# A change to a kernel

A Trainium2 kernel in raw Bass. Each change is traced through the code before it is run; then its result is given, and at the end why.

## The inputs

From the reference program:

~~~python
D_MODEL = 1024
BATCH = 1
SEQ = 1024
DEPTH = 1
DEC_BATCH = 8
DEC_SEQ = 8
PAST_LEN = 512
PAGE_SIZE = 128
DIFF_HEADS = 8
DIFF_HEAD_DIM = 64
DIFF_V_DIM = 2 * DIFF_HEAD_DIM
ROT_DIM = DIFF_HEAD_DIM // 4
ROPE_THETA = 500000.0
Q_BLOCK = 128
RET_HEADS = 4
RET_KEY_DIM = 256
RET_VALUE_DIM = 512
RET_THETA = 10000.0
RET_CHUNK = 128
FFN_HIDDEN = ((8 * D_MODEL // 3 + 255) // 256) * 256
NORM_EPS = 1e-5
NEG_INF = -1e30
DIFF_QK_W = DIFF_HEADS * 2 * DIFF_HEAD_DIM
DIFF_V_W = DIFF_HEADS * DIFF_V_DIM
RET_QK_W = RET_HEADS * RET_KEY_DIM
RET_V_W = RET_HEADS * RET_VALUE_DIM
IN_WIDTHS = (DIFF_QK_W, DIFF_QK_W, DIFF_V_W, RET_QK_W, RET_QK_W, RET_V_W, RET_V_W, D_MODEL, D_MODEL)
IN_W = sum(IN_WIDTHS)
kernel_name = "hybrid_diffattn_retention_decode_step"
F32 = jnp.float32
_drawn_inputs = setup_inputs
def setup_inputs(seed: int = 0) -> dict:
    key = jax.random.key(seed)
    ks = jax.random.split(key, 24)
    n_pages = PAST_LEN // PAGE_SIZE
    n_used = DEC_BATCH * n_pages
    n_phys = n_used + n_used // 4
    page_table = jax.random.permutation(ks[0], n_phys)[:n_used].reshape(DEC_BATCH, n_pages).astype(jnp.int32)
    def nrm(k, shape, scale):
        return scale * jax.random.normal(k, shape, F32)
    return {
        "x_prompt": nrm(ks[1], (BATCH, SEQ, D_MODEL), 1.0),
        "x_sample": nrm(ks[2], (DEC_BATCH, DEC_SEQ, D_MODEL), 1.0),
        "cache_k": nrm(ks[3], (DEPTH, n_phys, PAGE_SIZE, DIFF_HEADS, 2, DIFF_HEAD_DIM), 1.0),
        "cache_v": nrm(ks[4], (DEPTH, n_phys, PAGE_SIZE, DIFF_HEADS, DIFF_V_DIM), 1.0),
        "state_ret": nrm(ks[5], (DEPTH, DEC_BATCH, RET_HEADS, RET_KEY_DIM, RET_VALUE_DIM), 0.5),
        "page_table": page_table,
        "norm_mix_g": 1.0 + nrm(ks[6], (DEPTH, D_MODEL), 0.02),
        "w_in": nrm(ks[7], (DEPTH, D_MODEL, IN_W), D_MODEL ** -0.5),
        "b_gate": nrm(ks[8], (DEPTH, 2 * D_MODEL), 0.02),
        "lambda_q1": nrm(ks[9], (DEPTH, DIFF_HEAD_DIM), 0.1),
        "lambda_k1": nrm(ks[10], (DEPTH, DIFF_HEAD_DIM), 0.1),
        "lambda_q2": nrm(ks[11], (DEPTH, DIFF_HEAD_DIM), 0.1),
        "lambda_k2": nrm(ks[12], (DEPTH, DIFF_HEAD_DIM), 0.1),
        "subln_g": 1.0 + nrm(ks[13], (DEPTH, DIFF_V_DIM), 0.02),
        "w_pa": nrm(ks[14], (DEPTH, DIFF_V_W, D_MODEL), DIFF_V_W ** -0.5),
        "w_pb": nrm(ks[15], (DEPTH, RET_V_W, D_MODEL), RET_V_W ** -0.5),
        "w_o": nrm(ks[16], (DEPTH, D_MODEL, D_MODEL), D_MODEL ** -0.5),
        "norm_ffn_g": 1.0 + nrm(ks[17], (DEPTH, D_MODEL), 0.02),
        "w_gu": nrm(ks[18], (DEPTH, D_MODEL, 2 * FFN_HIDDEN), D_MODEL ** -0.5),
        "w_down": nrm(ks[19], (DEPTH, FFN_HIDDEN, D_MODEL), FFN_HIDDEN ** -0.5),
        "norm_final_g": 1.0 + nrm(ks[20], (D_MODEL,), 0.02),
    }
def setup_inputs(seed=0):
    import zlib
    import numpy as np
    out = dict(_drawn_inputs(seed))
    spreads = {}
    factors = {'b_gate': 8.0,
     'lambda_q1': 8.0,
     'lambda_k1': 8.0,
     'subln_g': 6.538,
     'norm_ffn_g': 4.284,
     'norm_final_g': 2.957}
    for name, (base, spread) in spreads.items():
        noise = np.random.default_rng([zlib.crc32(name.encode()), seed]).standard_normal(out[name].shape)
        drawn = base * np.exp(spread * noise) if base else spread * noise
        out[name] = __import__('jax').numpy.asarray(drawn.astype(out[name].dtype))
    for name, factor in factors.items():
        out[name] = (out[name] * factor).astype(out[name].dtype)
    return out
~~~

## The kernel

This version passes the check below. Parts that the changes do not touch are left out, as marked.

~~~python
import math
from contextlib import ExitStack
import numpy as np
import concourse.bass as bass
from concourse import mybir
F = mybir.dt.float32
R = mybir.dt.float32r
I32 = mybir.dt.int32
BF = mybir.dt.bfloat16
ALU = mybir.AluOpType
ACT = mybir.ActivationFunctionType
AX = mybir.AxisListType
D = 1024
TP = 1024
# ... lines 15 to 17 left out
NT = TP // 128 + 1
SAMPLE = NT - 1
KD = D // 128
# ... lines 21 to 23 left out
DH, DHD, DV = 8, 64, 128
# ... lines 25 to 31 left out
WN = 512
N_TM = 14
N_FM = 8
N_GU = FFN // 256
DOWN_K = [8, 8, 6]
CHUNKS = [(0, 384), (384, 384), (768, 320)]
RING = 6
# ... lines 39 to 45 left out
W_GU = W_O + 2
W_DN = W_GU + N_GU
# ... lines 48 to 58 left out
def v_names(n):
    return V_LAST if n == PAIRS - 1 else V_STEPS[plain(n)]
def s_names(n):
    return S_LAST if n == PAIRS - 1 else S_STEPS[plain(n)]
def pair_bank(n, block, c):
    if n == PAIRS - 1:
        return 4 + 2 * c + block if c < 2 else block
    return RING + c if n == 0 and block == 0 and c < 2 else 3 * block + c
def plain(n):
    return n < FRONT or n == PAIRS - 1
# ... lines 69 to 85 stand in the diff
    return TS if t == SAMPLE else 128
def banks_before(w):
    n = 0
# ... lines 89 to 109 left out
def hybrid_layer(nc, x_prompt, x_sample, cache_k, cache_v, state_ret, page_table, norm_mix_g, w_in, b_gate,
                 lambda_q1, lambda_k1, lambda_q2, lambda_k2, subln_g, w_pa, w_pb, w_o, norm_ffn_g, w_gu,
                 w_down, norm_final_g, c_ident, c_rope_diff, c_rope_ret, c_causal, c_comb,
# ... lines 113 to 115 left out
    sb = lambda name, shape, dt=F, st=ctx: st.enter_context(nc.sbuf_tensor(name, shape, dt))
    sem = lambda name: ctx.enter_context(nc.semaphore(name))
    proj = nc.dram_tensor("proj", [T, PW], F).ap()
    gates = nc.dram_tensor("gates", [4 * D, T], F).ap()
    a_t = nc.dram_tensor("a_t", [D, T], F).ap()
    r_t = nc.dram_tensor("r_t", [2 * D, T], F).ap()
    h_t = nc.dram_tensor("h_t", [FFN, T], F).ap()
    ident = sb("ident", [128, 128])
    gain = sb("gain", [128, T])
    rope_diff = sb("rope_diff", [128, NT, 2, 16])
    stage = [sb(f"stage{h}", [128, KD // 2, WN]) for h in range(2)]
    w_h = [sb(f"w_h{s}", [128, KD, WN], R) for s in range(2)]
    w_l = [sb(f"w_l{s}", [128, KD, WN], R) for s in range(2)]
# ... lines 129 to 149 left out
    def activations(n, st):
        return (sb(f"xt_h{n}", [128, KD, T], R, st), sb(f"xt_l{n}", [128, KD, T], R, st),
                sb(f"xs_hl{n}", [128, KD, 128], R, st), sb(f"acc{n}", [128, NT * D], F, st))
    st = ExitStack()
    xt_h1, xt_l1, xs_hl1, acc1 = activations(1, st)
# ... lines 155 to 161 left out
    psum = ctx.enter_context(nc.psum_tensor("psum", [128, 8, 512], F))
    stage_loaded = [sem("stage_loaded0"), sem("stage_loaded1")]
    ones_set = sem("ones_set")
# ... lines 165 to 167 left out
    w_high = sem("w_high")
# ... lines 169 to 174 left out
    ident_loaded = sem("ident_loaded")
    gain_loaded = sem("gain_loaded")
    dve_step = sem("dve_step")
    norm_sems = {n: {k: sem(f"{k}_{n}") for k in ("squares", "variance", "deviation", "scaled", "high")
                     if (n, k) != ("final", "high")} for n in ("mix", "ffn", "final")}
# ... lines 180 to 187 left out
    def w_source(w):
# ... lines 189 to 198 left out
        k0 = sum(DOWN_K[:chunk])
        return w_down[0].rearrange("(k p) n -> p k n", p=128)[:, k0:k0 + DOWN_K[chunk], n * WN:(n + 1) * WN]
    def load_half(sp, src, h, nk=KD):
        lo, hi = 4 * h, min(4 * h + 4, nk)
        mid = (lo + hi) // 2
        for a, b in ((lo, mid), (mid, hi)):
            sp.dma_start(stage[h][:, a - lo:b - lo, :], src[:, a:b, :]).then_inc(stage_loaded[h], 16)
    def load_w_half(sp, w, h):
        if w == W_DN:
# ... lines 208 to 213 stand in the diff
            load_w_half(sp, w, h)
    def load_w_in(sp, i, w):
        col = i * (2 * WN) + w * WN
        src = w_in[0].rearrange("(k p) n -> p k n", p=128)[:, :, bass.ds(col, WN)]
        for h in range(2):
            sp.wait_ge(w_split, i * 4 + (PIECES + 2 * (w - 1) + h + 1))
            load_half(sp, src, h)
    def load_pair(sp, n):
        if n < 2:
            sp.wait_ge(w_split, PIECES + 2 * W_GU)
# ... lines 224 to 226 left out
        for h in range(2):
            for u in range(2):
                sp.dma_start(stage[h][:, :, 256 * u + 128 * (n % 2):256 * u + 128 * (n % 2) + 128],
                             src[:, 4 * h:4 * h + 4, u * FFN + n * 128:u * FFN + (n + 1) * 128]).then_inc(
                                 stage_loaded[n % 2], 16)
    def gpsimd_program(pool):
        def split(w, s, nk=KD, used=None, beat=None, done=None, no=None, loaded=None):
# ... lines 234 to 237 left out
            no, loaded = (w, w * 32) if no is None else (no, loaded)
            for h in range(2):
# ... lines 240 to 242 left out
                for a, b in pairs:
                    src = stage[h][:, a - lo:b - lo, :]
                    if beat is not None:
                        pool.wait_ge(mix_ready, beat + (8 * h + a - lo) * 13 // 16 + 1)
                    last = nc.gpsimd.tensor_tensor(w_h[s][:, a:b, :], src, one.unsqueeze(1).to_broadcast([128, b - a, WN]),
                                                   ALU.mult)
                last.then_inc(w_high, 1)
                pool.wait_ge(w_high, no * 2 + (PIECES + h + 1))
                for a, b in pairs:
                    if beat is not None:
                        pool.wait_ge(mix_ready, beat + (8 * h + 4 + a - lo) * 13 // 16 + 1)
                    last = nc.gpsimd.tensor_tensor(w_l[s][:, a:b, :], stage[h][:, a - lo:b - lo, :],
                                                   w_h[s][:, a:b, :].bitcast(F), ALU.subtract)
                last.then_inc(w_split, 1)
        nc.gpsimd.memset(ones[:, :], 1.0).then_inc(ones_set, 1)
        nc.gpsimd.memset(exponent[:, :], -0.5).then_inc(ones_set, 1)
# ... lines 259 to 264 stand in the diff
        first_low(0)
        pool.wait_ge(mix_free, 2 + 2 * (NT - 1))
        first_low(1)
        def split_loop(w0, n):
# ... lines 269 to 273 left out
            with pool.Fori(0, n) as i:
                split(i * 2 + w0, w0 % 2, used=i * step + banks_before(w0 - 1))
                split(i * 2 + (w0 + 1), (w0 + 1) % 2, used=i * step + banks_before(w0))
        split_loop(2, 4)
        for w in range(W_VR, W_FM + 2):
            i = w - W_VR - 1
            split(w, w % 2, used=banks_before(w - 1), beat=max(0, 16 * i - 2) if 0 <= i < 4 else None)
        split_loop(16, 4)
        for w in range(W_PB, W_GU):
            split(w, w % 2, used=banks_before(w - 1))
        for n in range(PAIRS):
            for name in OPERANDS[plain(n)]:
                o = operand(n, name)
                pool.wait_ge(op_high, o + 1)
                nc.gpsimd.tensor_tensor(op_l(o), op_source(n, name), op_h(o).bitcast(F), ALU.subtract).then_inc(op_split, 1)
        for w in range(W_DN, N_W):
            first = {W_DN: operand(PAIRS - 1), W_DN + 1: N_OPERANDS}
            split(w, w % 2, W_NK[w], used=None if w in first else banks_before(w - 1), done=first.get(w),
                  no=tile_no(w), loaded=32 * W_GU + 64 * N_GU + 32 * (w - W_DN))
    def norm_no(tag, t):
        return LAST_ORDER.index(t) if tag == "final" else t
# ... lines 295 to 318 left out
    norm_banks = {"mix": (mix_full, mix_free, lambda g: RING + g % 2), "ffn": (bank_full, bank_free, lambda g: g % RING)}
    def scaled_rows(tag, t):
        p = rows(t)
        return x_rows[0:p, t, :] if tag == "mix" else edge[0:p, t % 2 * D:(t % 2 + 1) * D]
    def dve_scale_tile(dve, tag, src, t, place=None):
        p, s = rows(t), norm_sems[tag]
        if place is not None and t >= 2:
            dve.wait_ge(bank_full, place(1) + 1)
        nc.vector.scalar_tensor_tensor(scaled_rows(tag, t), src[0:p, t, :], rstd[0:p, t:t + 1], gain[0:p, 0:D], ALU.mult,
                                       ALU.mult).then_inc(s["scaled"], 1)
    def pe_norm_tile(pe, tag, t, place):
        p, (full, free, bank) = rows(t), norm_banks[tag]
        pe.wait_ge(norm_sems[tag]["scaled"], t + 1)
        for b in range(2):
            g = place(b)
            pe.wait_ge(free, g + 1)
            for k in range(4):
                last = nc.tensor.transpose(psum[:, bank(g), 128 * k:128 * k + p],
                                           scaled_rows(tag, t)[:, (4 * b + k) * 128:(4 * b + k + 1) * 128], ident[0:p, 0:p])
# ... lines 338 to 345 stand in the diff
                nc.scalar.copy(xs[:, 4 * b:4 * b + 4, 0:TS], transposed(tag, g, t))
            nc.scalar.copy(xh[:, 4 * b:4 * b + 4, t * 128:t * 128 + rows(t)],
                           transposed(tag, g, t)).then_inc(norm_sems[tag]["high"], 1)
    def dve_low_tile(dve, tag, t, place, xh, xl, xs):
        for b in range(2):
            g = place(b)
            dve.wait_ge(norm_sems[tag]["high"], 2 * t + b + 1)
            ks = slice(4 * b, 4 * b + 4)
            high = xh[:, ks, t * 128:t * 128 + rows(t)].bitcast(F)
            if t == SAMPLE:
                nc.vector.tensor_tensor(xs[:, ks, TS:2 * TS], transposed(tag, g, t), high, ALU.subtract)
            nc.vector.tensor_tensor(xl[:, ks, t * 128:t * 128 + rows(t)], transposed(tag, g, t), high,
                                    ALU.subtract).then_inc(norm_banks[tag][1], 1)
    def pe_token_tile(pe, xh, xl, xs, s, split, g, nk=KD, ready=None, ahead=None, behind=None, steps=None, pieces=False,
                      inside=None):
        for t, ks in steps or [(t, range(nk)) for t in range(NT)]:
            count, bank = g(t)
            if ks[0] == 0:
                if ahead is not None:
                    ahead(t)
                pe.wait_ge(bank_free, count + 1)
# ... lines 367 to 373 stand in the diff
                    pe.wait_ge(*state)
                at = slice(t * 128, t * 128 + 128)
                if t == SAMPLE:
                    passes = ((xs[:, k, :], w_h), (xs[:, k, :], w_l))
                else:
                    passes = ((xh[:, k, at], w_h), (xl[:, k, at], w_h), (xh[:, k, at], w_l))
                for n, (x, w) in enumerate(passes):
                    last = nc.tensor.matmul(psum[:, bank, :], x, w[s][:, k, :], start=k == 0 and n == 0,
                                            stop=k == nk - 1 and n == len(passes) - 1)
            if ks[-1] == nk - 1:
                last.then_inc(bank_full, 1)
                if behind is not None:
                    behind(t)
    def pe_feature_tile(pe, xh, xl, s, split, g, order=range(4), free=None, ready=None, beside=None):
        for j, m in enumerate(order):
# ... lines 389 to 392 left out
            for k in range(KD):
                if beside is not None:
                    beside(j, k)
                if j == 0 and k % 4 == 0:
                    pe.wait_ge(w_split, split + k // 4)
                if j == 0 and ready is not None:
                    pe.wait_ge(*ready(k))
                for n, (w, x) in enumerate(((w_h, xh), (w_h, xl), (w_l, xh))):
# ... lines 401 to 408 left out
    def sp_load_gain(sp, g):
        sp.dma_start(gain[:, 0:D], g.partition_broadcast(128)).then_inc(gain_loaded, 16)
# ... lines 411 to 413 left out
    def token_rows(x, xs, t):
        return x[0, t * 128:(t + 1) * 128, :] if t < SAMPLE else xs.rearrange("b t d -> (b t) d")
    def sp_project(sp):
# ... lines 417 to 425 stand in the diff
        load_w(sp, 1)
        sp.dma_start(rope_diff[:, :, :, :], c_rope_diff).then_inc(const_loaded, 16)
        sp_att_constants(sp)
# ... lines 429 to 445 left out
        def tiles(first, n, rotate, roped_before):
            with sp.Fori(first, first + n) as i:
                for j in range(2):
                    for t in range(NT):
                        if rotate:
                            store(i, j, t, (i - first) * (2 * NT) + (roped_before + NT * j + t + 1), None)
                        elif t == SAMPLE:
# ... lines 453 to 466 left out
    G_TM = 0
    def pe_project(pe):
        pe.wait_ge(ident_loaded, 16)
        pe_norm_tile(pe, "mix", 0, lambda b: b)
        def token_tiles(i, **more):
            for j in range(2):
                pe_token_tile(pe, xt_h1, xt_l1, xs_hl1, j, i * 4 + (PIECES + 2 * j + 1),
# ... lines 474 to 480 stand in the diff
            token_tiles(i)
        pe_kr_decode(pe)
        pe_vr_attention(pe)
        pe_gates(pe)
    def act_project(act):
        def first_high(w, ks):
            for k in ks:
                act.wait_ge(stage_loaded[k // 4], 32 * (w + 1))
                nc.scalar.copy(w_h[w][:, k, :], stage[k // 4][:, k % 4, :]).then_inc(w_high, 1)
# ... lines 490 to 506 stand in the diff
        act_att_constants(act)
        with act.Fori(0, W_KR // 2) as i:
            for u in range(2 * NT):
                t, g = u % NT, G_TM + u
# ... lines 511 to 513 left out
                nc.scalar.copy(slot, psum[0:rows(t), g % RING, :]).then_inc(raw_ready, 1)
                if t == SAMPLE:
                    act.wait_ge(raw_ready, i * (2 * NT) + (u + 1))
                    nc.scalar.copy(edge[0:TS, 2560:3072], psum[TS:2 * TS, g % RING, :]).then_inc(half_ready, 1)
# ... lines 518 to 526 left out
    def dve_project(dve):
        dve.sem_inc(bank_free, RING)
        dve.sem_inc(mix_free, 2)
# ... lines 530 to 540 stand in the diff
        dve.wait_ge(const_loaded, 32)
        def combine(i, u, n_half):
            p = edge[0:TS, u % 3 * WN:(u % 3 + 1) * WN]
# ... lines 544 to 580 left out
    NQ = TP // 128
    STEPS = DH * NQ
# ... lines 583 to 593 left out
    mix = att_view(TP)
# ... lines 595 to 613 left out
    x_full = sem("x_full")
# ... lines 615 to 627 left out
    X_AT = {}
# ... lines 629 to 635 left out
    X_LAST = ("O", 2 * DH - 1)
    X_ORDER = [("K", 0), ("Q", 0)] + [X_AT[n] for n in range(STEPS) if n in X_AT] + [X_LAST]
    X_LOADS = [x for x in X_ORDER if x[0] != "O"]
    def x_index(x):
        return X_ORDER.index(x)
# ... lines 641 to 646 left out
    def unit_beat(u):
# ... lines 648 to 650 left out
        for n in range(STEPS):
            done += sum(groups_in(n))
            if 8 * u + 8 <= done:
                return n
        return STEPS
    assert AHEAD + sum(sum(groups_in(n)) for n in range(STEPS)) + TAIL == N_GROUPS
    UNITS_OF = {n: [u for u in range(VR_UNITS) if unit_beat(u) == n] for n in range(-1, STEPS + 1)}
# ... lines 658 to 666 left out
    def sp_load_qk(sp, m):
        kind, half = X_LOADS[m]
        if m >= 2:
            sp.wait_ge(x_full, x_index(X_LOADS[m - 2]) + 1)
# ... lines 671 to 675 left out
    def sp_vr_attention(sp):
# ... lines 677 to 701 left out
        for n in range(STEPS):
# ... lines 703 to 709 left out
            if j in m_at and 4 * h + m_at[j] < len(X_LOADS):
# ... lines 711 to 720 left out
                sp.dma_start(a_t.rearrange("(h e) n -> e h n", e=DV)[:, :, TP:T], o_square).then_inc(s_a_stored, 16)
                sp_load_v(sp, 2)
            if n % 16 in (8, 14):
# ... lines 724 to 729 stand in the diff
                if n == STEPS - 2 and u % NT == SAMPLE or n >= STEPS - 1:
                    store_unit(u)
# ... lines 732 to 738 stand in the diff
        kind, half = x
        if x != X_LAST:
            pe.wait_ge(x_read, x_index(x))
# ... lines 742 to 744 left out
        else:
            m = X_LOADS.index(x)
            pe.wait_ge(qk_loaded[m % 2], 16 * (m // 2 + 1))
            blocks = qk_in[m % 2]
        for b in range(4):
            last = nc.tensor.transpose(psum[:, x_bank(x), b * 128:(b + 1) * 128], blocks[:, b, :], ident[:, :])
        last.then_inc(x_full, 1)
    def pe_vr_attention(pe):
# ... lines 753 to 756 left out
        def scores(n):
            h, qb = divmod(n, NQ)
            c1 = 2 * h + (1 if qb >= 4 else 0)
            for x in (("K", c1), ("Q", c1)):
                pe.wait_ge(x_read, x_index(x) + 1)
# ... lines 762 to 775 left out
        def transposes(n):
            qb = n % NQ
            pe.wait_ge(out_read, n)
            if n - 1 in X_AT:
                pe.wait_ge(x_read, x_index(X_AT[n - 1]) + 1)
            pe.wait_ge(mix_ready, n + 1)
            for b in range(qb + 1):
                last = nc.tensor.transpose(psum[:, TB + b // 4, b % 4 * 128:b % 4 * 128 + 128],
                                           mix[:, b * 128:(b + 1) * 128], ident[:, :])
# ... lines 785 to 806 left out
        for n in range(STEPS):
            before, behind = groups_in(n)
            if n + 1 < STEPS:
# ... lines 810 to 817 left out
    def act_vr_attention(act):
# ... lines 819 to 826 left out
        def keys(x):
            act.wait_ge(x_full, x_index(x) + 1)
            nc.scalar.copy(k_t[x[1] % 3], psum[:, XB, :]).then_inc(x_read, 1)
        def out_rows(n):
            qb, half = n % NQ, n // 4
            act.wait_ge(out_full, n + 1)
            if n % 4 == 0 and half >= 2:
                act.wait_ge(x_full, x_index(("O", half - 2)) + 1)
# ... lines 835 to 867 left out
    def act_att_constants(act):
        act.wait_ge(att_const, 96)
        nc.scalar.copy(causal_b, causal).then_inc(mask_ready, 1)
        nc.scalar.copy(ident_b, ident[:, :]).then_inc(mask_ready, 1)
# ... lines 872 to 885 left out
    def dve_vr_attention(dve):
# ... lines 887 to 905 left out
        def queries(x):
            dve.wait_ge(x_full, x_index(x) + 1)
            nc.vector.tensor_scalar(q_t[x[1] % 2], psum[:, XB, :], DHD ** -0.5, None, ALU.mult).then_inc(x_read, 1)
        def outputs(x):
            half = x[1]
            dve.wait_ge(x_full, x_index(x) + 1)
# ... lines 912 to 914 left out
            dve.wait_ge(x_read, x_index(x) + 1)
# ... lines 916 to 1030 left out
    def pe_token_groups(pe, w0):
        for u in range(VR_UNITS):
            w, t, g = w0 + u // NT, u % NT, NT * w0 + u
            if u >= 2 or w0 != W_KR:
                pe.wait_ge(bank_free, RING + g - 1)
# ... lines 1036 to 1131 left out
    def pe_kr_decode(pe):
# ... lines 1133 to 1193 left out
        pe.wait_ge(bank_free, RING + G_KR)
# ... lines 1195 to 1369 left out
    for half in ("high", "low"):
        sb(f"under_{half}", [128, KD * T], F, st)
    xs_flat = sb("xs_flat", [128, KD * 128], F, st)
# ... lines 1373 to 1404 left out
    n_loaded = sem("n_loaded")
# ... lines 1406 to 1434 left out
    def state_rows(x, i, b):
        return x[0, b, i, :, :].rearrange("(k p) e -> p k e", p=128)
    def gate_rows(x, i, n):
# ... lines 1438 to 1447 stand in the diff
    def sp_gates(sp):
        def wait_gates(i):
            for s in range(2):
# ... lines 1451 to 1501 left out
        def gate_steps():
            for row in range(ROWS):
                g, r = divmod(row, 4)
                i = row // 8
                for x in range(24):
# ... lines 1507 to 1532 left out
                        load_state(g + 1, 3)
                    if row % 8 == 5 and x == 9:
                        sp.wait_ge(n_stored, 16 * i)
# ... lines 1536 to 1541 stand in the diff
                        sp.dma_start(sample_rows(r_t, i), nr_gate).then_inc(n_stored, 16)
                    if (row, x) == (ROWS - 2, 23):
                        sp.wait_ge(s_a_stored, 16)
                        for j in range(3):
# ... lines 1546 to 1598 left out
            sp.wait_ge(gate_stored[s], 16 * (1 + ROWS // 2))
    def pe_gates(pe):
        def sample_piece(row, x):
# ... lines 1602 to 1608 stand in the diff
                        last = nc.tensor.transpose(psum[:, BN, (a + b) * TS:(a + b + 1) * TS],
                                                   src[:, b * 128:(b + 1) * 128], ident[0:TS, 0:TS])
                last.then_inc(nt_full, 1)
# ... lines 1612 to 1641 left out
            if (m, x) == (7, 4):
                pe.wait_ge(nn_ready, i + 1)
                pe.wait_ge(ns_ready, 2 * DB * (i + 1))
                for v in range(VT):
                    last = nc.tensor.transpose(psum[:, BN, v * 128:(v + 1) * 128], nr_rows[:, v * 128:(v + 1) * 128],
                                               ident[:, :])
                last.then_inc(nrr_full, 1)
        def last_row():
            row = ROWS - 1
            w, m, s = W_FM + row // 4, row % 4, row // 4 % 2
            for k in range(KD):
                for c, (a, width) in enumerate(CHUNKS):
# ... lines 1654 to 1656 left out
                    elif k == 0:
                        pe.wait_ge(bank_free, RING + G_FM + gate_holder(q) + 1)
                    sample_piece(row, 3 * k + c)
                    for n, (wt, x) in enumerate(((w_h, xt_h1), (w_h, xt_l1), (w_l, xt_h1))):
# ... lines 1661 to 1664 left out
                    elif c == 2:
                        last.then_inc(xt_free, 1)
                    yield
        def gate_groups():
            for q in range(3 * ROWS - 3):
                row, c = divmod(q, 3)
                w, m, s, (a, width) = W_FM + row // 4, row % 4, row // 4 % 2, CHUNKS[c]
                if q == 0:
                    pe.wait_ge(out_read, STEPS)
                elif q == 1:
                    pe.wait_ge(x_read, len(X_ORDER) - 1)
                else:
                    pe.wait_ge(bank_free, RING + G_FM + q - 1)
                for k in range(KD):
# ... lines 1679 to 1681 left out
                    for n, (wt, x) in enumerate(((w_h, xt_h1), (w_h, xt_l1), (w_l, xt_h1))):
# ... lines 1683 to 1692 left out
        def transposes(c):
            pe.wait_ge(rc_loaded, 32 * (c + 1))
            pe.wait_ge(pt_ready, c)
            for x, a in ((rq_in, 0), (rk_in, KT)):
                for k in range(KT):
                    last = nc.tensor.transpose(psum[:, BT, (a + k) * 128:(a + k + 1) * 128], x[:, k * 128:(k + 1) * 128],
                                               ident[:, :])
# ... lines 1700 to 1734 left out
        pe.wait_ge(x_read, len(X_ORDER))
# ... lines 1736 to 1758 left out
    def act_gates(act):
# ... lines 1760 to 1777 left out
        def unit(q):
# ... lines 1779 to 1792 left out
            else:
# ... lines 1794 to 1800 left out
                if c == 2:
                    act.wait_ge(bank_free, RING + G_FM + q + 1)
                    act.sem_inc(gate_ready, 1)
        def gate_steps():
            for row in range(ROWS):
                for x in range(24):
# ... lines 1807 to 1810 left out
                    if row == ROWS - 1 and x in HIGH_AT:
                        act_refill(act, 0, HIGH_AT.index(x))
# ... lines 1813 to 1857 left out
    def dve_gates(dve):
        def sample_piece(row, x):
            g, r = divmod(row, 4)
# ... lines 1861 to 1866 stand in the diff
                        last = nc.vector.tensor_tensor(
                            q_own[:, b, 4 * h:4 * h + 4, 8 * h:8 * h + 8],
                            nqk_t[:, b, 32 * h:32 * h + 32].rearrange("p (j t) -> p j t", t=DS),
# ... lines 1870 to 1916 left out
        def gate_steps():
            for row in range(ROWS):
                for x in range(24):
# ... lines 1920 to 1923 left out
                    if row == ROWS - 1 and x in LOW_AT:
                        dve_refill(dve, 0, LOW_AT.index(x))
# ... lines 1926 to 2061 left out
    v_done = sem("v_done")
# ... lines 2063 to 2086 left out
    def dve_refill(dve, q, k):
        n = q * KD + k
        dve.wait_ge(xh_ready, n + 1)
        if q < N_MERGE:
            nc.vector.tensor_tensor(xt_l2[:, k, :], refill_source(q, n), xt_h2[:, k, :].bitcast(F),
                                    ALU.subtract).then_inc(xt_ready, 1)
        else:
            nc.vector.tensor_tensor(xs_hl2[:, k, TS:2 * TS], m_t[:, k, TP:T], xs_hl2[:, k, 0:TS].bitcast(F), ALU.subtract)
            nc.vector.tensor_tensor(xt_l2[:, k, 0:TP], m_t[:, k, 0:TP], xt_h2[:, k, 0:TP].bitcast(F),
                                    ALU.subtract).then_inc(xt_ready, 1)
    def sp_finish(sp):
# ... lines 2098 to 2127 left out
        def store_h(n):
            sp.wait_ge(v_done, v_step(n, "h"))
# ... lines 2130 to 2179 left out
    def pe_finish(pe):
# ... lines 2181 to 2195 left out
        def plain_pair(n):
            for block, names in enumerate((("A11", "A12"), ("A21", "A22"))):
# ... lines 2198 to 2200 left out
                if n:
                    pe.wait_ge(v_done, v_step(n - 1, "g" if block == 0 and plain(n - 1) else "h" if plain(n - 1) else "c12"))
# ... lines 2203 to 2212 left out
        def product(n, name, x):
            o, no = operand(n, name), fast_no(n, name)
            if no >= 4:
                m, j = divmod(no - 4, 7)
                pe.wait_ge(v_done, v_step(FRONT + m, READ_BY[OPERANDS[False][j]]))
            elif no < 3:
                pe.wait_ge(v_done, v_step(FRONT - 1, "g" if no == 0 else "h"))
# ... lines 2220 to 2247 left out
        def first_gate():
            pe.wait_ge(bank_free, RING + o1_place("N", 2, 1) + 1)
            piece(0, 0, 0, range(KD))
            behind(NT)
            pe.wait_ge(bank_free, RING + o1_place("N", 5, 1) + 1)
# ... lines 2253 to 2255 left out
            pe.wait_ge(bank_free, RING + G_GU)
            for h in range(2):
                piece(0, 0, 2, range(4 * h, 4 * h + 4)).then_inc(op_done, 1)
        def last_pair(n):
            for c, read in enumerate(("u3", "u4", "c21")):
                pe.wait_ge(v_done, v_step(n - 1, read))
# ... lines 2262 to 2272 left out
        pe.wait_ge(v_done, v_step(PAIRS - 1, "g"))
        def last_pair_read(t):
            if t == 1:
                pe.wait_ge(v_done, v_step(PAIRS - 1, "h"))
# ... lines 2277 to 2282 left out
    def act_half(act, g, n):
        act.wait_ge(bank_full, g + 1)
        nc.scalar.copy(edge[0:TS, 2560:3072], psum[TS:2 * TS, g % RING, :]).then_inc(half_ready, 1)
        act.wait_ge(half_ready, n)
    def act_finish(act):
# ... lines 2288 to 2309 left out
        for t in range(NT + 2):
# ... lines 2311 to 2315 left out
            if t < NT:
                act.wait_ge(bank_free, RING + o1_place("O", t) + 1)
# ... lines 2318 to 2324 left out
        def plain_gate(n):
            act.wait_ge(op_done, operand(n, "A12") + 1)
            if n:
                act.wait_ge(v_done, v_step(n - 1, "h"))
# ... lines 2329 to 2331 left out
        def first_product(n):
            act.wait_ge(op_done, operand(n, "A11") + 1)
            act.wait_ge(v_done, v_step(n - 1, "h" if plain(n - 1) else "g2"))
            nc.scalar.copy(halves(part_a), both(n, "A11")).then_inc(s_done, 1)
        def fast_gate(n):
            act.wait_ge(v_done, v_step(n, "c11"))
            nc.scalar.activation(part_a, part_c(n), ACT.Sigmoid).then_inc(s_done, 1)
        def second_gate(n):
            act.wait_ge(v_done, v_step(n, "c12"))
# ... lines 2341 to 2365 left out
        act.wait_ge(v_done, v_step(PAIRS - 2, "h"))
# ... lines 2367 to 2371 left out
        for w in range(W_DN, N_W):
# ... lines 2373 to 2377 left out
            if w == N_W - 1:
                for t in range(NT - 2):
                    act.wait_ge(bank_free, RING + g + t + 1)
# ... lines 2381 to 2388 left out
        for t in LAST_ORDER[-2:]:
            act.wait_ge(bank_free, RING + dn_place(N_W - 1, t) + 1)
            act_square(act, "final", h_rows, t)
            act_deviation(act, "final", t)
    def dve_finish(dve):
        dve.wait_ge(state_stored, 16 * RH)
        for q in range(N_MERGE):
            for f in range(UNITS):
# ... lines 2397 to 2409 left out
                dve.wait_ge(bank_free, RING + G_M + 3 * (n + 1))
# ... lines 2411 to 2416 left out
        def add_rows(t, n, g, half):
# ... lines 2418 to 2423 left out
            nc.vector.tensor_tensor(h, h, psum[0:rows(t), g % RING, :], ALU.add).then_inc(bank_free, 1)
# ... lines 2425 to 2436 left out
        def sum_t(k):
# ... lines 2438 to 2451 left out
            nc.vector.tensor_tensor(t_sum(4, k), t_sum(2, k), t_sum(4, k), ALU.subtract).then_inc(t_step, 1)
# ... lines 2453 to 2457 left out
        def sum_weights(n):
# ... lines 2459 to 2466 left out
            nc.vector.tensor_tensor(a21, a11, a21, ALU.subtract).then_inc(sums_ready, 1)
        def last_sum(n):
# ... lines 2469 to 2471 left out
            nc.vector.tensor_tensor(a12, a12, s2_sum, ALU.subtract).then_inc(sums_ready, 1)
        def plain_steps(n, name):
            if name == "A12":
# ... lines 2475 to 2478 left out
                last.then_inc(v_done, 1)
            if name == "A22":
                dve.wait_ge(op_done, operand(n, "A22") + 1)
                dve.wait_ge(h_stored[n % 2], 16 * (1 + n // 2))
                dve.wait_ge(v_done, v_step(n, "g"))
# ... lines 2484 to 2487 left out
                last.then_inc(v_done, 1)
        def fast_steps(n, name):
            a, b, c, d = part_a, part_b, part_c(n), part_d(n)
            if name == "S2":
                dve.wait_ge(op_done, operand(n, "S2") + 1)
                dve.wait_ge(s_done, s_step(n, "p1"))
                dve.wait_ge(v_done, v_step(n - 1, "h"))
                nc.vector.tensor_tensor(halves(b), both(n, "S2"), halves(a), ALU.add).then_inc(v_done, 1)
            if name == "A12":
                dve.wait_ge(op_done, operand(n, "A12") + 1)
                dve.wait_ge(h_stored[n % 2], 16 * (1 + n // 2))
                nc.vector.tensor_tensor(halves(c), both(n, "A12"), halves(a), ALU.add).then_inc(v_done, 1)
                dve.wait_ge(s_done, s_step(n, "sig"))
                nc.vector.tensor_tensor(c, c, a, ALU.mult).then_inc(v_done, 1)
            if name == "S3":
                dve.wait_ge(op_done, operand(n, "S3") + 1)
                dve.wait_ge(v_done, v_step(n, "g"))
                nc.vector.tensor_tensor(halves(a), both(n, "S3"), halves(b), ALU.add).then_inc(v_done, 1)
            if name == "S1":
                dve.wait_ge(op_done, operand(n, "S1") + 1)
                dve.wait_ge(v_done, v_step(n, "u3"))
                nc.vector.tensor_tensor(halves(d), both(n, "S1"), halves(a), ALU.add).then_inc(v_done, 1)
                nc.vector.tensor_tensor(halves(b), both(n, "S1"), halves(b), ALU.add).then_inc(v_done, 1)
            if name == "A22":
                dve.wait_ge(op_done, operand(n, "A22") + 1)
                dve.wait_ge(v_done, v_step(n, "c22"))
                nc.vector.tensor_tensor(halves(a), halves(a), both(n, "A22"), ALU.subtract).then_inc(v_done, 1)
                dve.wait_ge(v_done, v_step(n, "c21"))
                nc.vector.tensor_tensor(c, c, a, ALU.mult).then_inc(v_done, 1)
            if name == "S4":
                dve.wait_ge(op_done, operand(n, "S4") + 1)
                dve.wait_ge(v_done, v_step(n, "u4"))
                nc.vector.tensor_tensor(halves(b), both(n, "S4"), halves(b), ALU.add).then_inc(v_done, 1)
                dve.wait_ge(s_done, s_step(n, "sig2"))
                nc.vector.tensor_tensor(b, b, a, ALU.mult).then_inc(v_done, 1)
                dve.wait_ge(v_done, v_step(n, "g2"))
                nc.vector.tensor_tensor(d, d, b, ALU.mult).then_inc(v_done, 1)
        for n in range(PAIRS - 1):
            for name in OPERANDS[plain(n)]:
# ... lines 2527 to 2532 left out
                place = (n, {"A12": "g", "A22": "h"}.get(name)) if plain(n) else None
                if place in T_LOW_AT:
                    low_t(T_LOW_AT[place])
                if place in T_SUM_AT:
                    sum_t(T_SUM_AT[place])
        def low(c, t):
            n, nk = c * NT + t, DOWN_K[c]
            dve.wait_ge(xh_ready, (N_MERGE + 1) * KD + n + 1)
            src = xin(n, nk * rows(t)).rearrange("p (k n) -> p k n", k=nk)
            if t == SAMPLE:
                dst, high = xs_hl2[:, 0:nk, TS:2 * TS], xs_hl2[:, 0:nk, 0:TS]
            else:
                dst, high = xt_l2[:, 0:nk, t * 128:(t + 1) * 128], xt_h2[:, 0:nk, t * 128:(t + 1) * 128]
            nc.vector.tensor_tensor(dst, src, high.bitcast(F), ALU.subtract).then_inc(xt_ready, 1)
# ... lines 2547 to 2549 left out
        for c, (a, width) in enumerate(CHUNKS):
            dve.wait_ge(s_done, s_step(n, S_LAST[c]))
            nc.vector.tensor_tensor(edge[:, a:a + width], psum[:, pair_bank(n, 0, c), 0:width], edge[:, a:a + width],
                                    ALU.mult).then_inc(v_done, 1)
            dve.wait_ge(op_done, operand(n) + (c + 1 if c < 2 else 4))
            dve.wait_ge(v_done, v_step(n, V_LAST[2 * c]))
            nc.vector.tensor_tensor(h[:, a:a + width], psum[:, pair_bank(n, 1, c), 0:width], edge[:, a:a + width],
                                    ALU.mult).then_inc(v_done, 1)
            if c < 2:
                for t in range(*DN_PART[c]):
                    low(0, t)
# ... lines 2561 to 2568 stand in the diff
                if n and c + 1 < len(DOWN_K):
                    low(c + 1, t)
                if w == N_W - 1:
# ... lines 2572 to 2601 left out
def tables():
# ... lines 2603 to 2641 left out
    return {"c_ident": np.eye(128, dtype=f), "c_rope_diff": rope_diff, "c_rope_ret": rope_ret,
            "c_causal": causal, "c_comb": comb,
            "c_ret": ret, "c_ret_new": ret_new, "c_ret_qdec": qdec}
_INS = ["x_prompt", "x_sample", "cache_k", "cache_v", "state_ret", "page_table", "norm_mix_g", "w_in", "b_gate",
# ... lines 2646 to 2663 left out
~~~

## The check

Each version is built for the chip and then run in the instruction-level simulator with its race detector on. The run must end, and the outputs must be finite and agree with the reference within bounds. A version can fail by a data race, a semaphore race, a deadlock, NaN or inf, wrong values, a read of memory that it has not written, or a refusal by the build. The simulator fills memory that was never written with NaN and refuses most reads of bytes that still belong to an earlier tile.

## Change 1, to the kernel above

~~~diff
--- before.py
+++ after.py
@@ -69,17 +69,20 @@
 def operand(n, name=None):
     return sum(len(OPERANDS[plain(m)]) for m in range(n)) + (OPERANDS[plain(n)].index(name) if name else 0)
 def v_step(n, name):
-    return sum(len(v_names(m)) for m in range(n)) + v_names(n).index(name) + 1
+    return len(BY_DVE) + sum(len(v_names(m)) for m in range(n)) + v_names(n).index(name) + 1
 def s_step(n, name):
     return sum(len(s_names(m)) for m in range(n)) + s_names(n).index(name) + 1
 N_OPERANDS = operand(PAIRS)
-DN_PART = [(0, 2), (2, 5), (5, NT)]
+DN_PART = [(0, 2), (2, 3), (3, NT)]
 LAST_ORDER = [*range(NT - 2), SAMPLE, NT - 2]
 def dn_place(w, t):
     return banks_before(w) + (LAST_ORDER.index(t) if w == N_W - 1 else t)
-PIECES = 2 * KD - 4
+BY_DVE = [5, 6, 7]
+PIECES = 2 * KD - len(BY_DVE) - 4
 def split_count(w, h):
-    return KD * w + 4 * (h + 1) if w < 2 else PIECES + 2 * w + h + 1
+    if w == 0:
+        return 4 * (h + 1) - (len(BY_DVE) if h else 0)
+    return KD - len(BY_DVE) + 4 * (h + 1) if w == 1 else PIECES + 2 * w + h + 1
 def tile_no(w):
     return w - N_GU if w >= W_DN else w
 def rows(t):
@@ -208,6 +211,8 @@
             sp.wait_ge(op_split, N_OPERANDS)
         elif w >= 1:
             sp.wait_ge(w_split, split_count(tile_no(w) - 1, h))
+            if (w, h) == (1, 1):
+                sp.wait_ge(v_done, len(BY_DVE))
         load_half(sp, w_source(w), h, W_NK[w])
     def load_w(sp, w):
         for h in range(2):
@@ -259,6 +264,8 @@
         pool.wait_ge(ones_set, 2)
         def first_low(w):
             for k in range(KD):
+                if w == 0 and k in BY_DVE:
+                    continue
                 pool.wait_ge(w_high, KD * w + k + 1)
                 nc.gpsimd.tensor_tensor(w_l[w][:, k, :], stage[k // 4][:, k % 4, :], w_h[w][:, k, :].bitcast(F),
                                         ALU.subtract).then_inc(w_split, 1)
@@ -338,8 +345,8 @@
             last.then_inc(full, 1)
     def transposed(tag, g, t):
         return psum[:, norm_banks[tag][2](g), :].rearrange("p (k n) -> p k n", k=4)[:, :, 0:rows(t)]
-    def act_high_tile(act, tag, t, place, xh, xs):
-        for b in range(2):
+    def act_high_tile(act, tag, t, place, xh, xs, bs=range(2)):
+        for b in bs:
             g = place(b)
             act.wait_ge(norm_banks[tag][0], g + 1)
             if t == SAMPLE:
@@ -367,7 +374,9 @@
             for k in ks:
                 if inside is not None and (t, k) in inside:
                     pe_norm_tile(pe, "mix", inside[t, k], lambda b: 2 * inside[t, k] + b)
-                if t == 0 and (pieces or k % 4 == 0):
+                if t == 0 and pieces and split == 1 and k in BY_DVE:
+                    pe.wait_ge(v_done, BY_DVE.index(k) + 1)
+                elif t == 0 and (pieces or k % 4 == 0):
                     pe.wait_ge(w_split, split + (k if pieces else k // 4))
                 state = ready(t, k) if ready is not None else None
                 if state is not None:
@@ -417,9 +426,9 @@
         def load_x(t):
             sp.dma_start(x_rows[0:rows(t), t, :], token_rows(x_prompt, x_sample, t)).then_inc(x_loaded[x_group(t)], 16)
         load_x(0)
+        sp_load_gain(sp, norm_mix_g[0])
+        sp.dma_start(ident[:, :], c_ident).then_inc(ident_loaded, 16)
         load_half(sp, w_source(0), 0)
-        sp.dma_start(ident[:, :], c_ident).then_inc(ident_loaded, 16)
-        sp_load_gain(sp, norm_mix_g[0])
         load_half(sp, w_source(0), 1)
         for t in range(1, NT):
             load_x(t)
@@ -474,7 +483,7 @@
                               lambda t: (i * (2 * NT) + (G_TM + NT * j + t), (G_TM + NT * j + t) % RING))
         inside = {(0, 7): 1, (1, 4): 2, (2, 2): 3, (2, 7): 4, (3, 4): 5, (4, 1): 6, (4, 6): 7, (5, 4): 8}
         for j in range(2):
-            pe_token_tile(pe, xt_h1, xt_l1, xs_hl1, j, KD * j + 1, lambda t: (G_TM + NT * j + t, (G_TM + NT * j + t) % RING),
+            pe_token_tile(pe, xt_h1, xt_l1, xs_hl1, j, (KD - len(BY_DVE)) * j + 1, lambda t: (G_TM + NT * j + t, (G_TM + NT * j + t) % RING),
                           ready=None if j else lambda t, k: (mix_free, 2 + 2 * t + k // 4 + 1) if k % 4 == 0 else None,
                           pieces=True, inside=None if j else inside)
         with pe.Fori(1, W_KR // 2) as i:
@@ -490,17 +499,23 @@
         def square(t):
             act.wait_ge(x_loaded[x_group(t)], X_GROUPS[x_group(t)] * 16)
             act_square(act, "mix", x_rows, t)
-        def high_tile(t):
-            act_high_tile(act, "mix", t, lambda b: 2 * t + b, xt_h1, xs_hl1)
+        def high_tile(t, bs=range(2)):
+            act_high_tile(act, "mix", t, lambda b: 2 * t + b, xt_h1, xs_hl1, bs)
         act.wait_ge(ones_set, 2)
         nc.scalar.activation(rstd[:, 0:1], ones[:, :], ACT.Sqrt)
         square(0)
         act_deviation(act, "mix", 0)
-        first_high(0, range(KD))
+        high_tile(0, [0])
+        first_high(0, [0])
+        high_tile(0, [1])
+        first_high(0, range(1, KD))
         for t in range(1, NT):
-            high_tile(t - 1)
+            if t == 2:
+                high_tile(t - 1)
             square(t)
             act_deviation(act, "mix", t)
+            if t > 2:
+                high_tile(t - 1)
             if 4 <= t < 8:
                 first_high(1, [2 * (t - 4), 2 * (t - 4) + 1])
         high_tile(NT - 1)
@@ -530,11 +545,18 @@
         def low_tile(t):
             dve_low_tile(dve, "mix", t, lambda b: 2 * t + b, xt_h1, xt_l1, xs_hl1)
         for t in range(NT):
-            if t:
+            if 1 <= t <= 2:
                 low_tile(t - 1)
+            if t == 1:
+                for k in BY_DVE:
+                    dve.wait_ge(w_high, k + 1)
+                    nc.vector.tensor_tensor(w_l[0][:, k, :], stage[1][:, k - 4, :], w_h[0][:, k, :].bitcast(F),
+                                            ALU.subtract).then_inc(v_done, 1)
             dve_rstd(dve, "mix", t)
             if t == 0:
                 dve.wait_ge(gain_loaded, 16)
+            if t > 2:
+                low_tile(t - 1)
             dve_scale_tile(dve, "mix", x_rows, t)
         dve_att_constants(dve)
         low_tile(NT - 1)
@@ -724,6 +746,9 @@
                 load_w_half(sp, W_VR + n // 16 + 2, 0 if n % 16 == 8 else 1)
             if n % 3 == 2 and n // 3 < 2 * NT:
                 copy_rows(n // 3)
+            if n == STEPS - 3:
+                sp.wait_ge(x_full, x_index(X_LOADS[-1]) + 1)
+                sp_load_qk_inputs(sp, 0)
         store_half(2 * DH - 2)
         for n in (STEPS - 2, STEPS - 1, STEPS):
             for u in UNITS_OF[n]:
@@ -732,7 +757,7 @@
         for s in range(3):
             sp.wait_ge(stored[s], 16 * (1 + (W_VR + 1) * NT // 3))
         sp.wait_ge(out_read, STEPS)
-        sp.wait_ge(x_full, len(X_ORDER) - 1)
+        sp.wait_ge(n_loaded, 32)
         sp_load_inputs(sp, 0)
         store_half(2 * DH - 1)
     def pe_turn(pe, x):
@@ -1438,10 +1463,11 @@
         return x[i * RV:(i + 1) * RV, n * 128:(n + 1) * 128].rearrange("(b e) n -> e b n", e=128)
     def sample_rows(x, i):
         return x[i * RV:(i + 1) * RV, TP:T].rearrange("(b e) n -> e b n", e=128)
-    def sp_load_inputs(sp, i):
+    def sp_load_qk_inputs(sp, i):
         sp.wait_ge(ns_ready, 2 * DB * i)
         for x, col in ((nq_in, QR), (nk_in, KR)):
             sp.dma_start(x, proj[TP:T, i * RK + col:(i + 1) * RK + col]).then_inc(n_loaded, 16)
+    def sp_load_inputs(sp, i):
         sp.dma_start(n_decay, c_ret_new[i]).then_inc(n_loaded, 16)
         sp.dma_start(n_qdec, c_ret_qdec[i]).then_inc(n_loaded, 16)
         sp.dma_start(nv_in, proj[TP:T, i * RV + VR:(i + 1) * RV + VR]).then_inc(n_loaded, 16)
@@ -1536,6 +1562,7 @@
                         wait_gates(i)
                         sp.dma_start(nr_gate, sample_rows(gates, i)).then_inc(ng_loaded, 16)
                     if row % 8 == 7 and x == 3 and i + 1 < RH:
+                        sp_load_qk_inputs(sp, i + 1)
                         sp_load_inputs(sp, i + 1)
                     if row % 8 == 7 and x == 11:
                         sp.wait_ge(n_ready, i + 1)
@@ -1602,7 +1629,7 @@
             g, r = divmod(row, 4)
             i, m = divmod(row, 8)
             if (m, x) == (0, 12):
-                pe.wait_ge(n_loaded, 80 * (i + 1))
+                pe.wait_ge(n_loaded, 80 * (i + 1) if i else 32)
                 pe.wait_ge(n_ready, i)
                 for src, a in ((nq_in, 0), (nk_in, KT)):
                     for b in range(KT):
@@ -1861,6 +1888,7 @@
             i, m = divmod(row, 8)
             if (m, x) == (0, 16):
                 dve.wait_ge(nt_read, i + 1)
+                dve.wait_ge(n_loaded, 80 * (i + 1))
                 dve.wait_ge(nr_full, 2 * i)
                 for b in range(KT):
                     for h in range(2):
@@ -2561,8 +2589,8 @@
         for w in range(W_DN, N_W):
             c, n = divmod(w - W_DN, 2)
             for t in LAST_ORDER if w == N_W - 1 else range(NT):
-                if c == 0 and n == 0 and t + 5 < NT:
-                    low(0, t + 5)
+                if c == 0 and n == 0 and t + 3 < NT:
+                    low(0, t + 3)
                 if w == W_DN:
                     dve.wait_ge(x_loaded[x_group(t)], 3 * X_GROUPS[x_group(t)] * 16)
                 add_rows(t, n, dn_place(w, t), N_TM + 3 + w - W_DN)
~~~

### Trace

1. Hunks.
- `v_step` gains an offset of 3. `DN_PART` becomes (0,2), (2,3), (3,9). `PIECES` goes 12 → 9, and `split_count` is rewritten.
- `load_w_half`: a `v_done` wait for (1,1), before `stage[1]` is reloaded.
- `first_low` skips k = 5, 6, 7 of tile 0.
- `act_high_tile` takes `bs`.
- `pe_token_tile` waits on `v_done` for those k.
- `sp_project`: DMA order.
- `pe_project`: split base 8j+1 → 5j+1.
- `act_project`, `dve_project`: reordered; VectorE now writes `w_l[0][:, 5:8]`.
- `sp_vr_attention`: `nq_in`/`nk_in` loaded at n = 61; the `x_full` wait moves; new `n_loaded` ≥ 32 wait.
- `sp_load_inputs` is split in two; the waits on `n_loaded` change on TensorE and VectorE.
- `dve_finish`: `low(0, t + 3)`.

2. `w_split` counts. GpSimd gives 5 increments for tile 0 (k 0–4) and 8 for tile 1, 13 in all. `split_count` gives (0,0) = 4, (0,1) = 5, (1,0) = 9, (1,1) = 13 and (2,0) = 9+4+1 = 14, which matches. TensorE with split = 1 waits 1..5 for k 0–4. With split = 6 it waits 6..13, and `split == 1` is false there. The Fori at i = 1, j = 0 waits 4+9+1 = 14. `load_w_in` at i = 0, w = 2, h = 0 waits 9+2+1 = 12. Is that too low for `stage[0]`? Its readers finish at count 9; h = 1 waits 13. Before the change the values were 15 and 16 against a total of 16, so both shift by 3.

3. `w_high` shares `PIECES`. `split` has `pool.wait_ge(w_high, no * 2 + (PIECES + h + 1))`. ScalarE's `first_high` still increments `w_high` for every k of both tiles, 16 in all; the diff calls `first_high(0, [0])` and `first_high(0, range(1, KD))`.
- Before: w = 2, h = 0 waited 4+12+1 = 17, which is 16 plus GpSimd's own high write.
- Now: 4+9+1 = 14, and 15 for h = 1.
- `first_low(1)` has already waited `w_high` ≥ 16, so both waits are met before the high write has completed.
- In general the wait is 2 * no + h + 10, while the write it should follow brings the count to 2 * no + h + 13. The guard is three short for every tile from 2 on.

4. What that wait orders. The high write is `nc.gpsimd.tensor_tensor(w_h[s][:, a:b, :], src, one...)`. The next instruction, `nc.gpsimd.tensor_tensor(w_l[s][:, a:b, :], stage[h]..., w_h[s][:, a:b, :].bitcast(F), ALU.subtract)`, reads those bytes. With `beat` None for w = 2, nothing else stands between them. The Trainium skill, GPSIMD Engine Reference, states that completion gates only what waits on the instruction's semaphore and does not hold back the next Pool instruction. Its measured stale read is for partitions another core wrote. Here each core rereads its own partitions, so the values may come out right. No semaphore now links this write to its read, though, and the passing code spent an exact wait on it. Lines 240 to 242 are left out, and they come before the high write, so they cannot supply the order. This is an unordered read-after-write on `w_h[0][:, 0:4]` at tile 2, present on every schedule.

5. Is it instead an ambiguous wait? The value 14 is reached by ScalarE's increments alone, and GpSimd observed 16 earlier. The wait is stale, not contested, so the fault shows on the memory.

6. The new VectorE lows. They read `stage[1][:, k-4]` and `w_h[0][:, k]` after `w_high` ≥ k+1. ScalarE increments in order k = 0..7, each after `stage_loaded[k // 4]` ≥ 32, so both reads are ordered. All operands are SBUF starting at partition 0, and `low` already writes float32r on VectorE. The reload of `stage[1]` waits `w_split` ≥ 5 (k = 4, GpSimd) and `v_done` ≥ 3, and through those waits ScalarE's copies k 4–7 are done as well. All later `v_done` waits shown go through `v_step`, which carries the +3.

7. Cycles at the start.
- ScalarE `high_tile(0,[0])` needs `mix_full` ≥ 1, which needs scaled 0. That needs rstd 0 and the gain, both available.
- `high_tile(0,[1])` needs g = 1, which the initial `mix_free` = 2 allows.
- VectorE at t = 1 runs low 0, then the three lows (ScalarE's `first_high` needs only DMAs), then rstd 1 and scale 1.
- TensorE at tile 0, k = 7 runs norm 1 (scaled ≥ 2, `mix_free` ≥ 4), then waits `v_done` ≥ 3, already met.
- At t = 2, high 1, low 1, square 2, rstd 2 and scale 2 follow in order.
- At t = 3, ScalarE runs square 3 and deviation 3, then high 2. VectorE runs rstd 3, low 2, scale 3, and norm 3 needs `mix_free` ≥ 8, given by low 2.
- `first_high(1, ...)` at t = 4 needs `load_w(sp, 1)`, which needs `w_split` 4 and 5 and `v_done` 3, all early.
- GpSimd's `mix_free` ≥ 18 arrives with low 7 at t = 8, and scale 8, norm 8, high 8 and low 8 do not depend on what GpSimd does after it.

No cycle appears. The scratch used by `act_square` and `dve_rstd` is in lines left out.

8. `n_loaded`. For i = 0, two DMAs give 32. SP waits for 32 before issuing the other three, so TensorE's wait at 32 can be met first only by those two, though TensorE itself is not ordered against the later increments. The total stays 80 per head, and VectorE now waits 80(i+1) before it uses the decay inputs. The early load follows `x_full` ≥ index of the last load + 1, which frees `qk_in`. Where `nq_in` lies, and whether the `proj` columns QR and KR are stored by n = 61, is in lines left out. The same holds for what the removed wait `x_full` ≥ len−1 guarded for the other three loads. This happens in the attention phase, after step 4.

9. Down-projection lows. c = 0 gives t 0, 1 and c = 1 gives t 2. The loop then gives t+3 for t = 0..5, which is 3..8. Every tile is covered once and in order, so the `xt_ready` counts hold. Each low is issued three tiles ahead of its `add_rows`. The ScalarE user of `DN_PART` is left out.

10. Weighing. The stale `w_high` wait of steps 3 and 4 is certain on every schedule and is met at tile 2's split, before the attention and finish changes run. The `n_loaded` wait at 32 is only a possible fault and comes later. The forecast is a data race on `w_h` between two GpSimd instructions. A pass would need the detector to treat Pool queue order as enough for this read.

Verdict before the run: it fails with a data race (chance of passing: 10 in 100).

### Result

The version failed with a data race.

~~~text
RaceCondition: Single-core race (core 0)
READ(w_h0) without proper synchronization with prior op WRITE(w_h0) which is Pool instruction #21, but this READ is only synchronized with Pool instructions through #19.
Prior Instruction I-101 :  PL TensorTensor wait:S[stage_loaded0]>=R[Pool_tmp_98] out=[dt.float32r@w_h0_set:[[4096, 128], [1, 512]]] in=[dt.float32@stage0_set:[[2048, 128], [1, 512]], dt.float32@ones_set:[[1, 128], [1, 1], [0, 512]]] op=AluOpType.mult 
Current Instruction I-110 :  PL TensorTensor wait:S[w_high]>=R[Pool_tmp_107] out=[dt.float32r@w_l0_set:[[4096, 128], [1, 512]]] in=[dt.float32@stage0_set:[[2048, 128], [1, 512]], dt.float32@w_h0_set:[[4096, 128], [1, 512]]] op=AluOpType.subtract 
~~~

## Trying a fix

Steps 3 and 4 found it: `I-101` (Pool #21) is the high write of `w_h0` and `I-110` its low read, synchronized only through #19. `PIECES` fell to 9 for `w_split`, while `w_high` still counts 16 copies; only this wait needs `len(BY_DVE)` added back.

~~~diff
--- before.py
+++ after.py
@@ -253,5 +253,5 @@
                                                    ALU.mult)
                 last.then_inc(w_high, 1)
-                pool.wait_ge(w_high, no * 2 + (PIECES + h + 1))
+                pool.wait_ge(w_high, no * 2 + (PIECES + len(BY_DVE) + h + 1))
                 for a, b in pairs:
                     if beat is not None:
~~~

The wait becomes 17 and 18 for tile 2, exactly 16 plus each high write, and stays exact at 2 * no + h + 13 for later tiles. No `w_split` wait moves. The added count is always reached by the write just before it, so no deadlock arises. The remaining risk is a fault hidden so far: the early `nq_in` and `nk_in` loads, the `n_loaded` waits, or the user of `DN_PART` in left-out lines. A pass is more likely than not. Chance of passing: 77 in 100.

The patched version passed the check.

The run confirms that the exact `w_high` wait clears the race and that the check finds no second fault behind it; the patched version was not run on a chip. The patch cures the fault: it restores the order of the kernel before the change, adds no more than that and keeps every hunk. No other printed wait on `w_high` uses `PIECES`. The remaining hunks passed only together, so none is proven alone.

## Why change 1 failed

The rule comes from the message: a Pool read must be synchronized with the Pool write whose bytes it takes, and the order of the Pool queue does not count. Before the change, the wait for 17 at tile 2 could be met only by GpSimd's own increment, and that protected the same two lines.

Harm on a chip is unsettled. The stale reads measured in the GPSIMD Engine Reference are across cores; here both accesses cover the same 128 partitions.

The trace in hindsight. The forecast of a data race was right. Step 3 decided it, with a wait three short for every tile from 2 on.

Step 4 is loose in one detail: "The next instruction ... reads those bytes". `I-101` writes one slice of 512, so a half likely takes several multiplies, and the others in `pairs` are issued before the low reads begin. None of them orders the read.

Step 10 calls the `n_loaded` wait at 32 "only a possible fault". It is safe: SP waits for 32 before it issues the other three loads, so their increments are ordered after the two that TensorE's wait counts.

Steps 7, 8 and 9 left points open on left-out lines. The patched version alters only the `w_high` wait, so it keeps the `n_loaded` waits, the moved `x_full` wait and the new `DN_PART`, and the check accepts them in the simulator.

To carry over. When a change moves work between engines and adjusts a constant that counts increments, list every wait that uses the constant and recount the increments of each semaphore separately. A wait value that falls to or below a count the engine has already waited for orders nothing new. One above that count but below the count that the guarded write brings can be met before that write has finished.
